# A change to a kernel

A Trainium2 kernel in raw Bass. Each change is traced through the code before it is run; then its result is given, and at the end why.

## The inputs

From the reference program:

~~~python
D_MODEL = 1024
BATCH = 1
SEQ = 512
DEPTH = 1
D_MIX = D_MODEL
A_HEADS = 8
A_HEAD_DIM = 64
A_WIDTH = A_HEADS * A_HEAD_DIM
IDX_HEADS = 8
IDX_DIM = 32
TOPK_MAX = 256
B_HEADS = 8
B_NOPE_DIM = 64
B_ROPE_DIM = 32
B_V_DIM = 64
B_WIDTH = B_HEADS * B_V_DIM
Q_LORA = 256
KV_LORA = 128
ROPE_THETA = 10000.0
Q_BLOCK = 128
DEEPNORM_ALPHA = (2 * DEPTH) ** 0.25
DEEPNORM_BETA = (8 * DEPTH) ** -0.25
LN_EPS = 1e-5
RMS_EPS = 1e-6
IN_SPLITS = (A_WIDTH, A_WIDTH, A_WIDTH, A_WIDTH, IDX_HEADS * IDX_DIM, IDX_DIM, IDX_HEADS,
             Q_LORA, KV_LORA, B_ROPE_DIM, B_WIDTH)
D_IN = sum(IN_SPLITS)
kernel_name = "hymba_dsa_mla_deepnorm_layer"
_drawn_inputs = setup_inputs
def setup_inputs(seed: int = 0) -> dict:
    key = jax.random.key(seed)
    ks = jax.random.split(key, 10)
    x = jax.random.normal(ks[0], (BATCH, SEQ, D_MODEL), jnp.float32)
    positions = jnp.broadcast_to(jnp.arange(SEQ, dtype=jnp.int32), (BATCH, SEQ))
    col_scale = jnp.concatenate([
        jnp.ones((2 * A_WIDTH,), jnp.float32),
        jnp.full((A_WIDTH,), DEEPNORM_BETA, jnp.float32),
        jnp.ones((D_IN - 3 * A_WIDTH,), jnp.float32)])
    w_in = jax.random.normal(ks[1], (DEPTH, D_MODEL, D_IN), jnp.float32) * (D_MODEL ** -0.5) * col_scale
    q_norm_g = 1.0 + 0.01 * jax.random.normal(ks[2], (DEPTH, Q_LORA), jnp.float32)
    w_uq = jax.random.normal(ks[3], (DEPTH, Q_LORA, B_HEADS * (B_NOPE_DIM + B_ROPE_DIM)), jnp.float32) * (Q_LORA ** -0.5)
    kv_norm_g = 1.0 + 0.01 * jax.random.normal(ks[4], (DEPTH, KV_LORA), jnp.float32)
    ukv_scale = jnp.concatenate([jnp.ones((B_NOPE_DIM,), jnp.float32),
                                 jnp.full((B_V_DIM,), DEEPNORM_BETA, jnp.float32)])
    w_ukv = (jax.random.normal(ks[5], (DEPTH, KV_LORA, B_HEADS, B_NOPE_DIM + B_V_DIM), jnp.float32)
             * (KV_LORA ** -0.5) * ukv_scale).reshape(DEPTH, KV_LORA, B_HEADS * (B_NOPE_DIM + B_V_DIM))
    w_out = jax.random.normal(ks[6], (DEPTH, D_MIX, D_MODEL), jnp.float32) * (D_MIX ** -0.5) * DEEPNORM_BETA
    ln_g = 1.0 + 0.01 * jax.random.normal(ks[7], (DEPTH, D_MODEL), jnp.float32)
    ln_b = 0.01 * jax.random.normal(ks[8], (DEPTH, D_MODEL), jnp.float32)
    return {"x": x, "positions": positions, "w_in": w_in, "q_norm_g": q_norm_g,
            "w_uq": w_uq, "kv_norm_g": kv_norm_g, "w_ukv": w_ukv, "w_out": w_out,
            "ln_g": ln_g, "ln_b": ln_b}
def setup_inputs(seed=0):
    import zlib
    import numpy as np
    out = dict(_drawn_inputs(seed))
    spreads = {}
    factors = {'q_norm_g': 8.0, 'w_uq': 3.33, 'kv_norm_g': 8.0, 'ln_g': 5.73, 'ln_b': 5.982}
    for name, (base, spread) in spreads.items():
        noise = np.random.default_rng([zlib.crc32(name.encode()), seed]).standard_normal(out[name].shape)
        drawn = base * np.exp(spread * noise) if base else spread * noise
        out[name] = __import__('jax').numpy.asarray(drawn.astype(out[name].dtype))
    for name, factor in factors.items():
        out[name] = (out[name] * factor).astype(out[name].dtype)
    return out
~~~

## The kernel

This version passes the check below. Parts that the changes do not touch are left out, as marked.

~~~python
import numpy as np
import concourse.bass as bass
from concourse import mybir
from contextlib import ExitStack
P = 128
SEQ, D_MODEL = 512, 1024
TT = SEQ // P
KT = D_MODEL // P
A_HEADS, A_DIM = 8, 64
A_WIDTH = A_HEADS * A_DIM
IDX_HEADS, IDX_DIM = 8, 32
TOP_K = min(256, SEQ // 4)
# ... lines 13 to 16 left out
ALPHA = 2 ** 0.25
LN_EPS, RMS_EPS = 1e-5, 1e-6
BANK = 512
FREQ_A, FREQ_B = A_DIM // 2, ROPE_D // 2
NEG = -3.0e38
TAKEN = -3.3e38
def build(nc, x, xT, positions, pos_row, freqs, w_in, q_norm_g, w_uq, kv_norm_g, w_ukv, w_out, ln_g, ln_b, out):
# ... lines 24 to 27 left out
    N_LAT = Q_LORA + KV_LORA + ROPE_D
# ... lines 29 to 31 left out
    G_IDX, G_LAT, G_Q, G_K, G_V, G_GA, G_GB = range(7)
# ... lines 33 to 44 left out
    LOADS = [None if q in SPLIT_LOADS else w_cols(*FRONT[2 * q], FRONT[2 * q][1] + 2) for q in range(KT)]
    LOADS += [w_cols(g, 2 * q, 2 * q + 2) for g in range(G_Q, NG) for q in range(KT // 2)]
    C_UQN = 2 * len(LOADS)
# ... lines 48 to 50 left out
    C_UKN = 2 * len(LOADS)
# ... lines 52 to 54 left out
    LOADS += [(w_out_v[:, k], BANK) for k in range(KT)]
    RING = 8
# ... lines 57 to 59 left out
    def loaded(c):
        q = c // 2
        return 16 * sum(2 if r in SPLIT_LOADS and r >= 2 else 1 for r in range(q % RPAIR, q + 1, RPAIR))
# ... lines 63 to 69 stand in the diff
    NPASS = 2 * TT
    BLOCKS = [(0, 3), (1, 2)]
    A_RANK = [v for block in BLOCKS for v in block]
    BLOCK_UNITS = 2 * HEADS
    TURN_RANK = [0, 1, 2, 3]
    def unit(u):
        if u < NU_A:
            n, r = divmod(u, BLOCK_UNITS)
            v, h = BLOCKS[n][r % 2], r // 2
        else:
            v, h = divmod(u, HEADS)
        m = ORDER[v % TT]
        return v, m, h, (m + 1) * P
    def turned_at(u):
        return [w for w, mine in ((u - A_T_LAG, range(NU_A)), (u - T_LAG, range(NU_A, NU))) if w in mine]
    def place_of(u):
        n, r = divmod(u, BLOCK_UNITS)
        start = PLACES[n][r % 2][r // 2 % 5]
        return start, start + unit(u)[3] * 4 / 1024
    def last_user(u):
# ... lines 90 to 96 stand in the diff
    G_AFTER = [turned_at(TURN_AT[i])[-1] for i in range(TT)]
    slots = []
    for u in range(NU):
        if not by_blocks(u):
            slots.append(u)
# ... lines 102 to 109 stand in the diff
    base = -(-nc.sbuf_base // 64) * 64
    def sb(name, kib, shape, dt=f32):
        return nc.alloc_sbuf_tensor_at(name, shape, dt, offset=base + int(kib * 1024))
# ... lines 113 to 116 left out
    w_hi = sb("w_hi", 32, [P, RING, BANK], f32r)
    w_lo = sb("w_lo", 48, [P, RING, BANK], f32r)
    wo_hi = sb("wo_hi", 32, [P, KT, 2, BANK], f32r)
    w_raw = sb("w_raw", 64, [P, RING, BANK])
# ... lines 121 to 128 stand in the diff
    ik_lo = sb("ik_lo", 88, [P, SEQ], f32r)
    latT_hi = sb("latT_hi", 80, [P, QL_T + 1, SEQ], f32r)
    latT_lo = sb("latT_lo", 86, [P, QL_T + 1, SEQ], f32r)
    oT0 = sb("oT0", 80, [P, 2, KT, P], f32r)
    wo_early = sb("wo_early", 80, [P, 2, 2, BANK])
    tmp = sb("tmp", 94, [P, 2, BANK])
    qpe_blk = sb("qpe_blk", 94, [P, B_HEADS, TT, ROPE_D])
    y = sb("y", 94, [P, D_MODEL])
# ... lines 137 to 151 left out
    kbT = sb("kbT", 114, [B_QK, B_HEADS, SEQ])
    kb_hi = sb("kb_hi", 154, [B_QK, B_HEADS, 2 * P], f32r)
# ... lines 154 to 162 stand in the diff
    lat_tok = sb("lat_tok", 143, [P, TT, N_LAT])
    gate = sb("gate", 138, [P, TT, D_MODEL])
    warm = sb("warm", 154, [P, P])
# ... lines 166 to 173 stand in the diff
    probsT = [sb(f"probsT{u}", place_of(u)[0], [P, unit(u)[3]]) for u in range(NU_A)]
    causal = sb("causal", 194, [P, SEQ])
    score = sb("score", 196, [P, (2 + 3 + 4) * P])
    trig = sb("trig", 200.5, [P, 2, TT, FREQ_B])
    ident = sb("ident", 202, [P, P])
    kpe_tok = sb("kpe_tok", 202.5, [P, TT, ROPE_D])
    small = sb("small", 203, [P, 256])
    pos_i = sb("pos_i", 204, [P, TT], i32)
    freq_sb = sb("freq_sb", 204.25, [P, 2 + FREQ_B])
    kpe_blk = sb("kpe_blk", 204.5, [P, TT, ROPE_D])
    def wo_lo(k, half):
        return wo_lo_a[:, (C_OUT + 2 * k + half) % RING] if k < KT // 2 else wo_lo_b[:, k - KT // 2, half]
# ... lines 186 to 201 left out
    with ExitStack() as ctx:
        ps = ctx.enter_context(nc.psum_tensor("ps", [P, 8, BANK], f32))
        acc, side = ps[:, 0:4], ps[:, 4:8]
        ps_o, ps_y, ps_s, ps_pT = ps[:, 0:2], ps[:, 2:4], ps[:, 4:6], ps[:, 6:8]
        def sem(name):
            return ctx.enter_context(nc.semaphore(name))
# ... lines 208 to 210 left out
        pos_loaded, norm_g_loaded, ln_loaded = sem("pos_loaded"), sem("norm_g_loaded"), sem("ln_loaded")
        early_loaded = [sem(f"early_loaded{i}") for i in range(2)]
        raw_b_loaded = [sem(f"raw_b_loaded{i}") for i in range(KT // 2)]
        xres_loaded = [sem(f"xres_loaded{i}") for i in range(2)]
# ... lines 215 to 226 left out
        acc_read = [sem(f"acc_read{i}") for i in range(4)]
# ... lines 228 to 240 left out
        q_hi_ready, k_hi_ready = sem("q_hi_ready"), sem("k_hi_ready")
        bias_ready = sem("bias_ready")
# ... lines 243 to 250 stand in the diff
        ob_ps_read = sem("ob_ps_read")
        o_ps_read, gate_a_scaled, gate_a_turned = sem("o_ps_read"), sem("gate_a_scaled"), sem("gate_a_turned")
        rinv_a_ready = sem("rinv_a_ready")
        oT_hi_ready, oT_lo_ready = sem("oT_hi_ready"), sem("oT_lo_ready")
        out_ps_ready, out_ps_read, y_ready = sem("out_ps_ready"), sem("out_ps_read"), sem("y_ready")
# ... lines 256 to 261 left out
        F_LOGIT = F_IK + 1
        LOGITS = [(m, (h,)) for m in (2, 3) for h in range(IDX_HEADS)] + [(1, (h, h + 4)) for h in range(4)]
        LOGITS_USED = [sum(len(heads) for m, heads in LOGITS[:i + 1]) for i in range(len(LOGITS))]
        F_LAT = F_LOGIT + len(LOGITS)
# ... lines 266 to 270 left out
        A_END = A_VB + TT
# ... lines 272 to 277 left out
        ACC_LAST = [last_seen(range(A_END), b) - (2 if b == 0 else 0) for b in range(4)]
        SIDE_LAST = [last_seen(range(F_END), b) for b in range(4)]
        def wait_chunk_used(eng, c):
            g, k = divmod(c, KT)
            if c < N_MIXED - 1:
                eng.wait_ge(chunk_used, c + 1)
            elif c == N_MIXED - 1:
                eng.wait_ge(acc_ready, TT)
            elif c < 2 * KT - 1:
                eng.wait_ge(chunk_used, c)
            elif c == 2 * KT - 1:
                eng.wait_ge(side_ready, TT)
            elif k < KT - 1:
                eng.wait_ge(chunk_used, (KT - 1) * g + k + 1)
            else:
                eng.wait_ge(acc_ready, TT * (ACC_GROUP[g] + 1))
# ... lines 294 to 298 left out
        def wait_tok(eng, g, m):
            if g == G_LAT:
                eng.wait_ge(side_read[m], 2)
            else:
                eng.wait_ge(acc_read[m], acc_seen(TT * ACC_GROUP[g] + m) + 2)
        def low_part(eng, src, dst, h):
# ... lines 305 to 311 stand in the diff
        def by_dve(u):
            return u < NU_A and u % 2 == 0
        def wait_copied(eng, u):
            n = sum(by_dve(w) for w in range(u + 1))
            if by_dve(u):
                eng.wait_ge(probsT_copied_dve, n)
            else:
                eng.wait_ge(probsT_copied, u + 1 - n - sum(by_blocks(w) for w in range(u + 1)))
        def copy_free(eng, u):
            if u < NU_A:
# ... lines 322 to 335 stand in the diff
                return gate[:, m, 0:A_WIDTH].rearrange("p (a b) -> p a b", a=4)
            return gate[:, :, A_WIDTH + m * P:A_WIDTH + (m + 1) * P]
        def oa_bank(v):
            return (ps_o, ps_y)[A_RANK.index(v) // 2][:, A_RANK.index(v) % 2]
        def oT_low(eng, i, b):
            dst = (oT0, oT1)[i % 2]
            n = SPLIT_ORDER.index((i, b))
            eng.wait_ge(oT_hi_ready, n + 1)
            if n > 0:
                eng.wait_ge(oT_lo_ready, n)
            eng.tensor_tensor(dst[:, 1, 4 * b:4 * b + 4, :], oT_src(i, b), dst[:, 0, 4 * b:4 * b + 4, :],
                              ALU.subtract).then_inc(oT_lo_ready, 1)
# ... lines 348 to 353 left out
        def _(sp):
            def load(q):
                if q >= RPAIR:
                    sp.wait_ge(w_lo_ready, 2 * (q - RPAIR) + 2)
                s = 2 * (q % RPAIR)
                if q in SPLIT_LOADS:
                    for c in (2 * q, 2 * q + 1):
                        g, k = FRONT[c]
                        src, n = w_cols(g, k, k + 1)
# ... lines 363 to 365 left out
                else:
                    src, n = LOADS[q]
# ... lines 368 to 402 left out
            sp.wait_ge(q_low_ready, A_HEADS)
            for a in range(P // SQ):
                place(a, kbT[NOPE:B_QK, 0:1, :], kpe_blk, kpe_placed)
            def load_early(k):
                if k >= KT // 2 + 2:
                    sp.wait_ge(wo_hi_ready, 2 * WO_ORDER.index(k - 2) + 2)
                sp.dma_start(wo_early[:, k % 2], w_out_v[:, k]).then_inc(early_loaded[k % 2], 16)
            for k in range(1, KT // 2):
                load(C_OUT // 2 + k)
            sp.wait_ge(acc_ready, A_VB)
            sp.wait_ge(kpe_placed, 16 * P // SQ)
            sp.dma_start(kbT[NOPE:B_QK, 1:B_HEADS, :],
                         kbT[NOPE:B_QK, 0:1, :].broadcast_to([ROPE_D, B_HEADS - 1, SEQ])).then_inc(kpe_copied, 16)
            load_early(KT // 2)
            sp.wait_ge(qpe_blocked, TT)
            load(C_OUT // 2)
            for a in range(P // SQ):
                place(a, qbT[NOPE:B_QK, :, :], qpe_blk[:, :, :, :].rearrange("p h m t -> p (h m) t"), qpe_placed)
            sp.wait_ge(acc_ready, A_END)
            for k in range(KT // 2 + 1, KT):
                load_early(k)
# ... lines 424 to 447 stand in the diff
            pool.memset(warm[:, :], 0.0).then_inc(warm_ready, 1)
# ... lines 449 to 467 left out
            def rotate_first_keys():
# ... lines 469 to 473 left out
                src, t1, t2 = (v.rearrange("p (a f) -> p a f", a=2)
# ... lines 475 to 516 left out
            for m in range(TT):
# ... lines 518 to 523 left out
                src, t1, t2 = (v.rearrange("p (h a f) -> p h a f", a=2, f=FREQ_B)
# ... lines 525 to 574 left out
            def root(i):
                pool.wait_ge(var_ready, i + 1)
                pool.tensor_tensor(rstd, aggr[:, 2:3], minus_half[:, 0:1], ALU.pow).then_inc(rstd_ready, 1)
            def split_queries():
                t = slice(ORDER[PARTS_OF % TT] * P, (ORDER[PARTS_OF % TT] + 1) * P)
                hi = qb_parts[:, :, SEQ - P:SEQ]
                pool.wait_ge(scores_ready, NU_A + HEADS)
# ... lines 582 to 588 left out
            def split_keys(h):
                keys = slice(0, 2 * P)
                pool.wait_ge(scores_ready, NU_A + HEADS + h + 1)
# ... lines 592 to 594 left out
            pool.wait_ge(pv_done, NU_A)
            split_queries()
            for h in range(HEADS // 2):
                split_keys(h)
# ... lines 599 to 607 stand in the diff
            pool.tensor_tensor(y_last[:, cols], y_last[:, cols], lnb[:, cols], ALU.add).then_inc(last_ready, 1)
        @block.scalar
        def _(act):
# ... lines 611 to 627 left out
            def evac_group(g):
# ... lines 629 to 635 left out
                if g == G_LAT:
                    for m in range(TT):
# ... lines 638 to 641 left out
                        src = side[:, m, front_cols(G_LAT, m).stop - front_cols(G_LAT, m).start - N_LAT:][:, 0:N_LAT]
# ... lines 643 to 658 left out
            def relu_unit(i):
                m, heads = LOGITS[i]
                n, N = F_LOGIT + i, len(heads) * (m + 1) * P
# ... lines 662 to 672 left out
            def high_parts(src, dst, i, done):
                for a in range(2):
                    rows = slice(A_DIM * a, A_DIM * (a + 1))
# ... lines 676 to 720 left out
            def exp_unit(u):
                N = unit(u)[3]
# ... lines 723 to 725 left out
            for first, dst in ((A_QN, qbT), (A_KN, kbT)):
                for p in range(4):
                    act.wait_ge(acc_ready, first + p + 1)
                    act.activation(dst[0:NOPE, 2 * p, :], acc[0:NOPE, p], ACT.Copy).then_inc(acc_read[p], 1)
# ... lines 730 to 732 left out
            def copy_vb(m):
                act.wait_ge(acc_ready, A_VB + m + 1)
                act.activation(vb[:, m, :], acc[:, m], ACT.Copy).then_inc(acc_read[m], 2)
            def copy_probsT(u):
                N = unit(u)[3]
                act.wait_ge(transposed, slot_of[u] + 1)
                dst = copy_free(act, u)
# ... lines 740 to 746 stand in the diff
                if i == 0 and b == 0:
                    act.wait_ge(wo_hi_ready, 2 * KT)
                if i >= 2 and b == 0:
                    act.wait_ge(out_ps_ready, 2 * (i - 1))
                if b == 0:
                    act.wait_ge(o_ps_read, TURN_RANK.index(i) + 1)
                else:
                    act.wait_ge(ob_ps_read, i + 1)
                act.activation((oT0, oT1)[i % 2][:, 0, 4 * b:4 * b + 4, :], oT_src(i, b), ACT.Copy).then_inc(oT_hi_ready, 1)
            def turn_gate(i):
                n = slot_of[i,]
                act.wait_ge(transposed, n + 1)
                act.activation(gate[:, ORDER[i], 0:A_WIDTH], ps_pT[:, n % 2], ACT.Copy).then_inc(gate_a_turned, 1)
            for u in range(NU + T_LAG):
# ... lines 761 to 768 left out
                for t in range(1, TT - 1):
                    if u == HIGH_AT[t]:
                        copy_oT_hi(t, 0)
                if 2 <= u < A_HALF_AT:
# ... lines 773 to 776 left out
                if u == HIGH_AT[0]:
                    copy_oT_hi(0, 0)
# ... lines 779 to 788 stand in the diff
            act.wait_ge(last_centred, 1)
            act.wait_ge(rstd_ready, TT)
            act.activation(y_last[:, cols], y_last[:, cols], ACT.Copy, scale=rstd).then_inc(last_scaled, 1)
            act.wait_ge(last_ready, 1)
            act.dma_start(out[ORDER[TT - 1] * P:(ORDER[TT - 1] + 1) * P, cols], y_last[:, cols]).then_inc(stored, 16)
        @block.vector
        def _(dve):
# ... lines 796 to 862 left out
            for m in range(TT):
                wait_tok(dve, G_LAT, m)
                for j, (a, b) in enumerate(((0, Q_LORA), (Q_LORA, Q_LORA + KV_LORA))):
                    src = lat_tok[:, m, a:b]
# ... lines 867 to 885 left out
            for i, (m, heads) in enumerate(LOGITS):
                N = (m + 1) * P
# ... lines 888 to 932 left out
            def mask_unit(u):
                v, m, h, N = unit(u)
                a = v < TT
                bias = spans[m - 1] if a and m > 0 else causal[:, SEQ - N:SEQ]
                scale = (A_DIM if a else B_QK) ** -0.5
                dve.wait_ge(scores_ready, u + 1)
# ... lines 939 to 945 stand in the diff
                                       scalar=3.0e38, op0=ALU.add, op1=ALU.min,
                                       accum_out=neg_max[:, u % 8:u % 8 + 1]).then_inc(masked_ready, 1)
            for first, dst in ((A_QN, qbT), (A_KN, kbT)):
                for p in range(4):
                    dve.wait_ge(acc_ready, first + p + 1)
                    V.tensor_copy(dst[0:NOPE, 2 * p + 1, :], acc[NOPE:P, p]).then_inc(acc_read[p], 1)
                if first == A_QN:
                    for u in range(2):
                        mask_unit(u)
            def copy_probsT(u):
                dve.wait_ge(transposed, slot_of[u] + 1)
                V.tensor_copy(copy_free(dve, u), ps_pT[:, slot_of[u] % 2, 0:unit(u)[3]]).then_inc(probsT_copied_dve, 1)
            def row_sums_a(n):
                dve.wait_ge(probs_ready, BLOCK_UNITS * (n + 1))
                if n > 0:
                    dve.wait_ge(gate_a_scaled, 2 * n)
                V.reciprocal(rinv_a, row_sum[:, BLOCK_UNITS * n:BLOCK_UNITS * (n + 1)]).then_inc(rinv_a_ready, 1)
            def gate_oaT(v):
                half = gate[:, ORDER[v], 0:A_WIDTH]
                dve.wait_ge(gate_a_turned, TURN_RANK.index(v) + 1)
                dve.wait_ge(pv_done, BLOCK_UNITS * (A_RANK.index(v) // 2 + 1))
                V.tensor_tensor(half, oa_bank(v), half, ALU.mult).then_inc(o_ps_read, 1)
            def normalise_b(u):
                N, c = unit(u)[3], sum_col(u)
                dve.wait_ge(probs_ready, u + 1)
                if by_blocks(u):
# ... lines 972 to 986 stand in the diff
                    for p in range(4):
                        wait_tok(dve, G_GB, p)
                dve.wait_ge(pv_done, NU_A + HEADS * (i + 1))
                V.tensor_tensor(oT_src(i, 1), ps_o[:, i % 2].rearrange("p (a b) -> p a b", a=4), oT_src(i, 1),
                                ALU.mult).then_inc(ob_ps_read, 1)
            def ln_residual(i, b):
                cols, v = PIECES[i][b], held(i, b)
                src = out_ps(i, b)
                if b == 0:
                    dve.wait_ge(xres_loaded[i % 2], 16 * (i // 2 + 1))
                    if 0 < i < TT - 1:
                        dve.wait_ge(stored, 32 * i)
                dve.wait_ge(out_ps_ready, 2 * i + b + 1)
                V.scalar_tensor_tensor(out=v, in0=x_res[:, i % 2, cols], scalar=ALPHA, in1=src,
                                       op0=ALU.mult, op1=ALU.add).then_inc(out_ps_read, 1)
                dve.wait_ge(out_ps_read, 2 * i + b + 1)
                n = BANK if i < TT - 1 else BANK // 2
                for a in range((cols.stop - cols.start) // n):
                    at = 6 * (cols.start // n + a)
                    step(V.bn_stats(stats[:, at:at + 6], v[:, a * n:(a + 1) * n]))
            def ln_stats(i):
                dve.wait_ge(dve_step, count[0])
                after(V.bn_aggr(aggr[:, 0:2], stats[:, 0:12 if i < TT - 1 else 24]))
                V.tensor_scalar(aggr[:, 2:3], aggr[:, 1:2], LN_EPS, None, ALU.add).then_inc(var_ready, 1)
            def ln_centre(i, b):
                cols, v = PIECES[i][b], held(i, b)
                if i == 0 and b == 0:
                    dve.wait_ge(ln_loaded, 32)
                ins = V.scalar_tensor_tensor(out=v, in0=v, scalar=aggr[:, 0:1], in1=lng[:, cols], op0=ALU.subtract, op1=ALU.mult)
                if i == TT - 1 and b == 2:
                    ins.then_inc(last_centred, 1)
                else:
                    step(ins)
            def ln_scale(i, b):
                cols, v = PIECES[i][b], y_of(i)
                dve.wait_ge(dve_step, count[0])
                dve.wait_ge(rstd_ready, i + 1)
# ... lines 1024 to 1033 stand in the diff
                if u == NU_A + 1:
                    row_sums_a(1)
                if u >= 2:
                    mask_unit(u)
                if by_blocks(u - T_LAG):
                    turn_blocks(u - T_LAG)
# ... lines 1040 to 1052 left out
                for t in range(1, TT - 1):
                    if u == HIGH_AT[t] + 1:
                        oT_low(V, t, 0)
                for t in range(TT - 2):
# ... lines 1057 to 1076 stand in the diff
                    ln_residual(t, b)
                ln_stats(t)
                for b in pieces if t < TT - 1 else (2, 0, 1):
                    ln_centre(t, b)
                for b in pieces if t < TT - 1 else (0, 1):
                    ln_scale(t, b)
        @block.tensor
        def _(pe):
            mm = nc.tensor.matmul
# ... lines 1086 to 1089 left out
            def front_bank(g, m):
                cols = front_cols(g, m)
                return (acc if g == G_IDX else side)[:, m, 0:cols.stop - cols.start]
            def mixed_chunks():
                for step in range(N_MIXED + LO_LAG):
# ... lines 1095 to 1102 left out
                    if c >= 0:
# ... lines 1104 to 1106 left out
                        for m in front_tiles(g):
                            t, cols = slice(m * P, (m + 1) * P), front_cols(g, m)
# ... lines 1109 to 1114 left out
            def latent_chunks():
                for c in range(N_MIXED, 2 * KT):
# ... lines 1117 to 1119 left out
                    for m in range(TT):
                        t, cols = slice(m * P, (m + 1) * P), front_cols(G_LAT, m)
# ... lines 1122 to 1156 left out
            def idx_transposes(n):
# ... lines 1158 to 1162 left out
                bank = fill(n)
# ... lines 1164 to 1171 left out
            def idx_logits(i):
                banks = [fill(F_LOGIT + i + b) for b in range(4)]
                m, rounds = LOGITS[i][0], len(LOGITS[i][1])
                N, t = (m + 1) * P, slice((m - 1) * P, m * P)
# ... lines 1176 to 1178 left out
                for a in range(rounds):
                    for j, (x, y) in enumerate(((iq_hi, ik_hi), (iq_hi, ik_lo), (iq_lo, ik_hi))):
                        for b in range(4):
                            h = LOGITS[i + b][1][a]
                            rows = slice(IDX_DIM * (h % 4), IDX_DIM * (h % 4 + 1))
# ... lines 1184 to 1186 left out
            def lat_transposes():
                pe.wait_ge(lat_normed, 2 * TT)
                for t in range(QL_T + 1):
                    bank = fill(F_LAT + t)
# ... lines 1191 to 1224 left out
            for p in range(4):
                pe.wait_ge(acc_read[p], acc_seen(A_QN + p))
                for t in range(QL_T):
                    s, cols = (C_UQN + t) % RING, slice(p * P, (p + 1) * P)
# ... lines 1229 to 1231 left out
            def scores(u):
                v, m, h, N = unit(u)
# ... lines 1234 to 1268 left out
            for p in range(4):
                pe.wait_ge(acc_read[p], acc_seen(A_KN + p))
                s, cols = C_UKN % RING, slice(p * P, (p + 1) * P)
                products(acc[:, p], ((w_hi[:, s, cols], latT_hi[:, QL_T, :]), (w_hi[:, s, cols], latT_lo[:, QL_T, :]),
                                     (w_lo[:, s, cols], latT_hi[:, QL_T, :])), True, True).then_inc(acc_ready, 1)
            def values_b(n):
                m, j = divmod(n, 3)
                if j == 0:
                    pe.wait_ge(acc_read[m], acc_seen(A_VB + m))
# ... lines 1278 to 1282 left out
            def slot(n):
                if n < 2:
                    pe.wait_ge(side_read[2 + n], SIDE_LAST[2 + n])
                elif not isinstance(slots[n - 2], int):
                    pe.wait_ge(gate_a_turned, TURN_RANK.index(slots[n - 2][0]) + 1)
                else:
                    wait_copied(pe, slots[n - 2])
                return ps_pT[:, n % 2]
            def transposes(u):
# ... lines 1292 to 1340 stand in the diff
                                ins.then_inc(pv_done, 1)
            def gate_transposes(i):
                m = ORDER[i]
                bank = slot(slot_of[i,])
                pe.wait_ge(gate_a_scaled, A_RANK.index(i) + 1)
                for j in range(4):
                    ins = nc.tensor.transpose(bank[:, j * P:(j + 1) * P], gate[:, m, j * P:(j + 1) * P], ident[:, :])
                ins.then_inc(transposed, 1)
            def out_products(i, a, z):
                last, steps = i == TT - 1, out_steps(i)
                for n in range(a, z):
                    b, k, j = steps[n]
                    first, final = n == steps.index((b, 0, 0)), n == steps.index((b, KT - 1, 2))
                    cols = PIECES[i][b]
                    half, wcols = cols.start // BANK, slice(cols.start % BANK, cols.start % BANK + cols.stop - cols.start)
                    if b == 0 and j in (0, 2) and k in (0, KT // 2):
                        pe.wait_ge((oT_hi_ready, None, oT_lo_ready)[j], SPLIT_ORDER.index((i, int(k > 0))) + 1)
                    if i == 0 and n in (0, 3 * KT):
                        pe.wait_ge(w_lo_ready, C_OUT + (KT if n == 0 else 2 * KT))
                    if first:
                        if last:
                            if b < 2:
                                pe.wait_ge(masked_ready, NU)
                            else:
# ... lines 1365 to 1390 stand in the diff
                for n, at_u in enumerate(VB_AT):
                    if u == at_u:
                        values_b(n)
# ... lines 1394 to 1415 stand in the diff
FIRST_KEYS_AT = 19
PET_AT = [12, 12, 12, 12]
WO_ORDER = (1, 3, 4, 0, 2, 5, 6, 7)
VB_AT = [2, 2, 2, 4, 4, 6, 6, 8, 10, 14, 16, 18]
TURN_AT = [28, 36, 38, 44]
# ... lines 1421 to 1427 stand in the diff
def kernel(**inputs):
    import concourse.bacc as bacc
# ... lines 1430 to 1461 left out
~~~

## The check

Each version is built for the chip and then run in the instruction-level simulator with its race detector on. The run must end, and the outputs must be finite and agree with the reference within bounds. A version can fail by a data race, a semaphore race, a deadlock, NaN or inf, wrong values, a read of memory that it has not written, or a refusal by the build. The simulator fills memory that was never written with NaN and refuses most reads of bytes that still belong to an earlier tile.

## Change 1, to the kernel above

~~~diff
--- before.py
+++ after.py
@@ -63,7 +63,7 @@
     ACC_GROUP = {g: n for n, g in enumerate((G_IDX, G_Q, G_K, G_V, G_GA, G_GB))}
     ORDER = [3, 2, 1, 0]
     SQ = 32
-    TURNED = 2 * TT - 2
+    TURNED = (TT + 1, TT + 2, TT + 3)
     HEADS = A_HEADS
     NU_A = TT * HEADS
     NU = 2 * NU_A
@@ -90,7 +90,9 @@
         a, b = place_of(u)
         return max([w for w in range(u) if place_of(w)[0] < b and a < place_of(w)[1]], default=None)
     def by_blocks(u):
-        return unit(u)[0] == TURNED
+        return unit(u)[0] in TURNED
+    def block_count(u):
+        return sum(by_blocks(w) for w in range(u + 1))
     def sum_col(u):
         v, m, h, N = unit(u)
         return HEADS * (A_RANK.index(v) if v < TT else v) + h
@@ -102,8 +104,7 @@
         for i in range(TT):
             if u == G_AFTER[i]:
                 slots.append((i,))
-    SPLIT_ORDER = [(0, 0), (0, 1), (1, 0), (1, 1), (2, 0), (3, 0), (2, 1), (3, 1)]
-    OUT_AT = [NU_A + HEADS * (i + 1) + OT_AT + 2 for i in range(TT)]
+    SPLIT_ORDER = [(0, 0), (0, 1), (1, 0), (2, 0), (1, 1), (3, 0), (2, 1), (3, 1)]
     PIECES = [[slice(0, BANK), slice(BANK, D_MODEL)]] * (TT - 1) + [[slice(0, BANK), slice(BANK, BANK + BANK // 2),
                                                                     slice(BANK + BANK // 2, D_MODEL)]]
     slot_of = {x: n for n, x in enumerate(slots)}
@@ -121,8 +122,8 @@
     wo_lo_a = sb("wo_lo_a", 64, [P, RING, BANK], f32r)
     qpe_tok = sb("qpe_tok", 76, [P, TT, B_HEADS * ROPE_D])
     x_res = sb("x_res", 178, [P, 2, D_MODEL])
-    lng = sb("lng", 186, [P, D_MODEL])
-    lnb = sb("lnb", 190, [P, D_MODEL])
+    lng = sb("lng", 88, [P, D_MODEL])
+    lnb = sb("lnb", 196, [P, D_MODEL])
     iq_hi = sb("iq_hi", 80, [P, 2, SEQ - P], f32r)
     iq_lo = sb("iq_lo", 83, [P, 2, SEQ - P], f32r)
     ik_hi = sb("ik_hi", 86, [P, SEQ], f32r)
@@ -154,9 +155,8 @@
     kb_parts = sb("kb_parts", 114, [B_QK, B_HEADS, SEQ], f32r)
     qb_parts = sb("qb_parts", 0, [B_QK, B_HEADS, SEQ], f32r)
     PARTS_OF = NPASS - 2
-    NB = (ORDER[TURNED % TT] + 1) * P // SQ // 4
-    turn_st = sb("turn_st", 170, [P, 4, HEADS, NB, SQ])
-    turn_pT = sb("turn_pT", 162, [P, 4, HEADS, NB, SQ])
+    turn_st = {v: sb(f"turn_st{v}", kib, [P, 4, HEADS, ORDER[v % TT] + 1, SQ]) for v, kib in zip(TURNED, (182, 174, 186))}
+    turn_pT = {v: sb(f"turn_pT{v}", kib, [P, 4, HEADS, ORDER[v % TT] + 1, SQ]) for v, kib in zip(TURNED, (162, 162, 190))}
     relu = sb("relu", 130, [P, 4, BANK])
     vb = sb("vb", 130, [P, TT, B_HEADS * V_DIM])
     idx_tok = sb("idx_tok", 138, [P, TT, N_IDX])
@@ -166,8 +166,7 @@
     va = sb("va", 154, [P, TT, A_WIDTH])
     qaT = sb("qaT", 162, [P, A_HEADS, SEQ], f32r)
     oT1 = sb("oT1", 24, [P, 2, KT, P], f32r)
-    probsT_b = [sb(f"probsT_b{j}", kib, [P, BANK]) for j, kib in enumerate((162, 164, 166, 168, 170, 172, 174, 176, 88, 90, 196, 198))]
-    short_b = [sb(f"short_b{n}", 88 + n / 2, [P, unit(NU - HEADS + n)[3]]) for n in range(HEADS)]
+    probsT_b = [sb(f"probsT_b{j}", kib, [P, BANK]) for j, kib in enumerate((162, 164, 166, 168, 170, 172, 174, 176))]
     probs = sb("probs", 16, [P, NPROBS, BANK])
     trig_tmp = sb("trig_tmp", 178, [P, 2, TT * FREQ_B])
     rope_tmp = sb("rope_tmp", 114, [P, 2, TT, (IDX_HEADS + 1) * IDX_DIM])
@@ -243,8 +242,8 @@
         scores_ready, masked_ready, probs_ready = sem("scores_ready"), sem("masked_ready"), sem("probs_ready")
         transposed, probsT_copied, probsT_copied_dve = sem("transposed"), sem("probsT_copied"), sem("probsT_copied_dve")
         pv_done = sem("pv_done")
-        sums_b_ready, scaled_b, blocks_turned, blocks_placed = (sem("sums_b_ready"), sem("scaled_b"), sem("blocks_turned"),
-                                                                sem("blocks_placed"))
+        sums_b_ready, scaled_b, blocks_turned = sem("sums_b_ready"), sem("scaled_b"), sem("blocks_turned")
+        blocks_placed = {v: sem(f"blocks_placed{v}") for v in TURNED}
         qb_hi_ready, qb_low_ready = sem("qb_hi_ready"), sem("qb_low_ready")
         kb_hi_ready, kb_low_ready = sem("kb_hi_ready"), sem("kb_low_ready")
         rinv_ready, normalised = sem("rinv_ready"), sem("normalised")
@@ -305,7 +304,7 @@
             rows, low = slice(A_DIM * (h % 2), A_DIM * (h % 2 + 1)), slice(A_DIM * (1 - h % 2), A_DIM * (2 - h % 2))
             return eng.tensor_tensor(dst[low, h, :], src[rows, h // 2, :], dst[rows, h, :], ALU.subtract)
         def out_ps(i, b):
-            bank = (ps_s[:, 0], ps_s[:, 1], ps_o[:, 0])[b] if i == TT - 1 else ps_y[:, b]
+            bank = (ps_s[:, 0], ps_s[:, 1], ps_o[:, 0])[b] if i == TT - 1 else (ps_pT if i == 1 else ps_y)[:, b]
             return bank[:, 0:PIECES[i][b].stop - PIECES[i][b].start]
         def held(i, b):
             return out_ps(i, b) if i == TT - 1 and b < 2 else y_of(i)[:, PIECES[i][b]]
@@ -322,14 +321,17 @@
                 if last_user(u) is not None:
                     eng.wait_ge(pv_done, HEADS * (last_user(u) // HEADS + 1))
                 return probsT[u][:, :]
-            if u >= NU - HEADS:
-                eng.wait_ge(pv_done, NU_A + 2 * HEADS)
-            elif u >= NU_A + len(probsT_b):
-                eng.wait_ge(pv_done, HEADS * ((u - len(probsT_b)) // HEADS + 1))
             return probsT_of(u)
         def probsT_of(u):
-            n = u - (NU - HEADS)
-            return short_b[n][:, :] if n >= 0 else probsT_b[(u - NU_A) % len(probsT_b)][:, 0:unit(u)[3]]
+            return probsT_b[u - NU_A][:, 0:unit(u)[3]]
+        def place_blocks(eng, v, rows):
+            eng.wait_ge(blocks_turned, block_count(HEADS * (v + 1) - 1))
+            if v < NPASS - 1:
+                eng.wait_ge(pv_done, NU_A + HEADS * (v - TT))
+            for c in rows:
+                for a in range(4):
+                    eng.dma_start(turn_pT[v][SQ * c:SQ * (c + 1), a],
+                                  turn_st[v][SQ * a:SQ * (a + 1), c]).then_inc(blocks_placed[v], 16)
         def oT_src(i, b):
             m = ORDER[i]
             if b == 0:
@@ -424,24 +426,30 @@
             sp.wait_ge(scores_ready, NU_A)
             for k in range(KT // 2, KT):
                 sp.dma_start(wo_raw_b[:, k - KT // 2], w_out_v[:, k]).then_inc(raw_b_loaded[k - KT // 2], 16)
-            sp.dma_start(lng[:, :], ln_g.broadcast_to([P, D_MODEL])).then_inc(ln_loaded, 16)
-            sp.dma_start(lnb[:, :], ln_b.broadcast_to([P, D_MODEL])).then_inc(ln_loaded, 16)
-            for i in range(2):
+            def load_rows(i):
                 m = ORDER[i]
-                sp.dma_start(x_res[:, i, :], x[m * P:(m + 1) * P, :]).then_inc(xres_loaded[i], 16)
-            for i, m in enumerate(ORDER):
-                if i == 1:
-                    sp.wait_ge(blocks_turned, HEADS)
-                    sp.wait_ge(pv_done, NU_A + 2 * HEADS)
-                    for c in range(4):
-                        for a in range(4):
-                            sp.dma_start(turn_pT[SQ * c:SQ * (c + 1), a], turn_st[SQ * a:SQ * (a + 1), c]).then_inc(blocks_placed, 16)
+                sp.dma_start(x_res[:, i % 2, :], x[m * P:(m + 1) * P, :]).then_inc(xres_loaded[i % 2], 16)
+            def store_rows(i):
+                m = ORDER[i]
                 for b, cols in enumerate(PIECES[i][0:2]):
                     sp.wait_ge(y_ready, 2 * i + b + 1)
                     sp.dma_start(out[m * P:(m + 1) * P, cols], y_of(i)[:, cols]).then_inc(stored, 16)
-                if i + 2 < TT:
-                    m2 = ORDER[i + 2]
-                    sp.dma_start(x_res[:, i, :], x[m2 * P:(m2 + 1) * P, :]).then_inc(xres_loaded[i], 16)
+            load_rows(0)
+            sp.wait_ge(pv_done, NU_A)
+            sp.dma_start(lng[:, :], ln_g.broadcast_to([P, D_MODEL])).then_inc(ln_loaded, 16)
+            sp.dma_start(lnb[:, :], ln_b.broadcast_to([P, D_MODEL])).then_inc(ln_loaded, 16)
+            place_blocks(sp, TT + 1, range(4))
+            sp.wait_ge(blocks_placed[TT + 1], 16 * 16)
+            load_rows(1)
+            store_rows(0)
+            place_blocks(sp, TT + 2, range(2))
+            sp.wait_ge(blocks_placed[TT + 2], 16 * 16)
+            load_rows(2)
+            place_blocks(sp, TT + 3, range(2))
+            store_rows(1)
+            load_rows(3)
+            for i in (2, 3):
+                store_rows(i)
             sp.wait_ge(stored, 16 * sum(len(pieces) for pieces in PIECES))
         @block.gpsimd
         def _(pool):
@@ -599,9 +607,9 @@
             oT_low(pool, 0, 1)
             for h in range(HEADS // 2, HEADS):
                 split_keys(h)
-            for i in range(1, TT - 2):
-                oT_low(pool, i, 1)
-            for i in range(TT):
+            root(0)
+            oT_low(pool, 1, 1)
+            for i in range(1, TT):
                 root(i)
             cols = PIECES[TT - 1][2]
             pool.wait_ge(last_scaled, 1)
@@ -740,7 +748,7 @@
                 act.activation(dst, ps_pT[:, slot_of[u] % 2, 0:N], ACT.Copy).then_inc(probsT_copied, 1)
             def scale_b(u):
                 N, n = unit(u)[3], u % HEADS
-                act.wait_ge(sums_b_ready, n + 1)
+                act.wait_ge(sums_b_ready, block_count(u))
                 act.activation(probs[:, u % NPROBS, 0:N], probs[:, u % NPROBS, 0:N], ACT.Copy,
                                scale=rinv[:, n:n + 1]).then_inc(scaled_b, 1)
             def copy_oT_hi(i, b):
@@ -779,10 +787,13 @@
                 for t in range(TT):
                     if u == TURN_AT[t]:
                         turn_gate(t)
-                if 0 < i < TT - 1 and j == OT_AT + 1:
-                    copy_oT_hi(i - 1, 1)
-                if u == NU:
-                    copy_oT_hi(TT - 1, 0)
+                for t in range(TT - 2):
+                    if u == GATE_B_AT[t] + 1:
+                        copy_oT_hi(t, 1)
+                if u == PLACE_AT:
+                    place_blocks(act, TT + 2, range(2, 4))
+            copy_oT_hi(TT - 1, 0)
+            place_blocks(act, TT + 3, range(2, 4))
             copy_oT_hi(TT - 2, 1)
             copy_oT_hi(TT - 1, 1)
             cols = PIECES[TT - 1][2]
@@ -939,7 +950,7 @@
                 if u == 0:
                     dve.wait_ge(bias_ready, 1)
                 if by_blocks(u - NPROBS):
-                    dve.wait_ge(blocks_turned, (u - NPROBS) % HEADS + 1)
+                    dve.wait_ge(blocks_turned, block_count(u - NPROBS))
                 elif u >= NPROBS:
                     dve.wait_ge(transposed, slot_of[u - NPROBS] + 1)
                 V.tensor_tensor_reduce(out=probs[:, u % NPROBS, 0:N], in0=ps_s[:, u % 2, 0:N], in1=bias, scale=-scale,
@@ -972,15 +983,17 @@
                     V.reciprocal(rinv[:, u % 8:u % 8 + 1], row_sum[:, c:c + 1]).then_inc(sums_b_ready, 1)
                     return
                 V.reciprocal(rinv[:, u % 8:u % 8 + 1], row_sum[:, c:c + 1]).then_inc(rinv_ready, 1)
-                dve.wait_ge(rinv_ready, u - NU_A + 1 - (HEADS if u >= (TURNED + 1) * HEADS else 0))
+                dve.wait_ge(rinv_ready, u - NU_A + 1)
                 V.tensor_scalar(probs[:, u % NPROBS, 0:N], probs[:, u % NPROBS, 0:N], rinv[:, u % 8:u % 8 + 1], None,
                                 ALU.mult).then_inc(normalised, 1)
             def turn_blocks(u):
-                N, h = unit(u)[3], u % HEADS
-                dve.wait_ge(scaled_b, h + 1)
-                if h == 0:
+                v, m, h, N = unit(u)
+                dve.wait_ge(scaled_b, block_count(u))
+                if h == 0 and v == TT + 2:
                     dve.wait_ge(pv_done, NU_A + HEADS)
-                V.transpose(turn_st[:, :, h].rearrange("p c j t -> p j c t"),
+                if h == 0 and v == TT + 3:
+                    dve.wait_ge(blocks_placed[TT + 1], 16 * 16)
+                V.transpose(turn_st[v][:, :, h].rearrange("p c j t -> p j c t"),
                             probs[:, u % NPROBS, 0:N].rearrange("p (j c t) -> p j c t", c=4, t=SQ)).then_inc(blocks_turned, 1)
             def gate_obT(i):
                 if i == 0:
@@ -1024,10 +1037,9 @@
                 V.scalar_tensor_tensor(out=v[:, cols], in0=held(i, b), scalar=rstd, in1=lnb[:, cols],
                                        op0=ALU.mult, op1=ALU.add).then_inc(y_ready, 1)
             def ln_schedule(t):
-                u = OUT_AT[t]
-                return [(u + 6, lambda: ln_residual(t, 0)), (u + 8, lambda: ln_residual(t, 1)), (u + 9, lambda: ln_stats(t)),
-                        (u + 9, lambda: ln_centre(t, 0)), (u + 10, lambda: ln_centre(t, 1)),
-                        (u + 10, lambda: ln_scale(t, 0)), (u + 11, lambda: ln_scale(t, 1))]
+                takes = (lambda: ln_residual(t, 0), lambda: ln_residual(t, 1), lambda: ln_stats(t), lambda: ln_centre(t, 0),
+                         lambda: ln_centre(t, 1), lambda: ln_scale(t, 0), lambda: ln_scale(t, 1))
+                return list(zip(LN_AT[t], takes))
             for u in range(NU):
                 if u - NORM_LAG >= NU_A:
                     normalise_b(u - NORM_LAG)
@@ -1057,20 +1069,22 @@
                     for at_u, take in ln_schedule(t):
                         if at_u == u:
                             take()
-                if 0 < i < TT - 1 and j == OT_AT:
-                    gate_obT(i - 1)
+                for t in range(TT - 2):
+                    if u == GATE_B_AT[t]:
+                        gate_obT(t)
+            for u in range(NU, NU + T_LAG):
+                if u - NORM_LAG < NU:
+                    normalise_b(u - NORM_LAG)
+                turn_blocks(u - T_LAG)
             late = [take for at_u, take in ln_schedule(TT - 3) if at_u >= NU]
-            for u in range(NU - NORM_LAG, NU):
-                normalise_b(u)
-            for take in late[:-2]:
+            oT_low(V, TT - 1, 0)
+            late[0]()
+            gate_obT(TT - 2)
+            oT_low(V, TT - 2, 1)
+            for take in late[1:]:
                 take()
-            oT_low(V, TT - 1, 0)
-            for take in late[-2:]:
-                take()
-            for t in range(TT - 2, TT):
-                gate_obT(t)
-            for t in range(TT - 2, TT):
-                oT_low(V, t, 1)
+            gate_obT(TT - 1)
+            oT_low(V, TT - 1, 1)
             for t in range(TT - 2, TT):
                 pieces = range(len(PIECES[t]))
                 for b in pieces:
@@ -1292,49 +1306,44 @@
                 v, m, h, N = unit(u)
                 bank = slot(slot_of[u])
                 pe.wait_ge(*((probs_ready, u + 1) if u < NU_A else
-                             (normalised, u - NU_A + 1 - (HEADS if u >= (TURNED + 1) * HEADS else 0))))
+                             (normalised, u - NU_A + 1)))
                 for j in range(m + 1):
                     ins = nc.tensor.transpose(bank[:, j * P:(j + 1) * P], probs[:, u % NPROBS, j * P:(j + 1) * P], ident[:, :])
                 ins.then_inc(transposed, 1)
-            def outputs(u):
-                v, m, h, N = unit(u)
-                if v < TT:
-                    if u % HEADS < HEADS - 1:
-                        return
-                    if u % BLOCK_UNITS == HEADS - 1:
-                        for b in range(2):
-                            bank = 2 * (u // BLOCK_UNITS) + b
-                            pe.wait_ge(acc_read[bank], ACC_LAST[bank])
-                        for t in range(TT):
-                            wait_tok(pe, G_V, t)
-                    for w in (u - 7, u - 6, u - 3, u - 2):
-                        v, m, h, N = unit(w)
+            def outputs_a(u):
+                if u % HEADS < HEADS - 1:
+                    return
+                if u % BLOCK_UNITS == HEADS - 1:
+                    for b in range(2):
+                        bank = 2 * (u // BLOCK_UNITS) + b
+                        pe.wait_ge(acc_read[bank], ACC_LAST[bank])
+                    for t in range(TT):
+                        wait_tok(pe, G_V, t)
+                for w in (u - 7, u - 6, u - 3, u - 2):
+                    v, m, h, N = unit(w)
+                    for a in range(2):
+                        wait_copied(pe, w + 2 * a)
+                    for j in range(m + 1):
                         for a in range(2):
-                            wait_copied(pe, w + 2 * a)
-                        for j in range(m + 1):
-                            for a in range(2):
-                                ins = mm(oa_bank(v)[A_DIM * a:A_DIM * (a + 1), h // 2 * P:(h // 2 + 1) * P],
-                                         va[:, j, (h + a) * A_DIM:(h + a + 1) * A_DIM],
-                                         probsT[w + 2 * a][:, j * P:(j + 1) * P], start=(j == 0), stop=(j == m))
-                                if j == m:
-                                    ins.then_inc(pv_done, 1)
-                    return
-                if h < HEADS - 1 or v == NPASS - 2:
-                    return
-                for w in range(u - (2 * HEADS if v == NPASS - 1 else HEADS) + 1, u, 2):
-                    v, m, h, N = unit(w)
+                            ins = mm(oa_bank(v)[A_DIM * a:A_DIM * (a + 1), h // 2 * P:(h // 2 + 1) * P],
+                                     va[:, j, (h + a) * A_DIM:(h + a + 1) * A_DIM],
+                                     probsT[w + 2 * a][:, j * P:(j + 1) * P], start=(j == 0), stop=(j == m))
+                            if j == m:
+                                ins.then_inc(pv_done, 1)
+            def outputs_b(v):
+                for w in range(HEADS * v, HEADS * (v + 1), 2):
+                    _, m, h, N = unit(w)
                     i = v - TT
                     if h == 0:
                         pe.wait_ge(*((o_ps_read, TURN_RANK.index(A_RANK[i]) + 1) if i < 2 else (ob_ps_read, i - 1)))
-                    if v == TURNED:
-                        if h == 0:
-                            pe.wait_ge(blocks_placed, 16 * 16)
-                    else:
+                        if v in TURNED:
+                            pe.wait_ge(blocks_placed[v], 16 * 16)
+                    if v not in TURNED:
                         for a in range(2):
                             wait_copied(pe, w + a)
                     for j in range(m + 1):
                         for a in range(2):
-                            pT = turn_pT[:, :, h + a, j] if v == TURNED else probsT_of(w + a)[:, j * P:(j + 1) * P]
+                            pT = turn_pT[v][:, :, h + a, j] if v in TURNED else probsT_of(w + a)[:, j * P:(j + 1) * P]
                             ins = mm(ps_o[A_DIM * a:A_DIM * (a + 1), i % 2, h // 2 * P:(h // 2 + 1) * P],
                                      vb[:, j, (h + a) * V_DIM:(h + a + 1) * V_DIM], pT, start=(j == 0), stop=(j == m))
                             if j == m:
@@ -1365,26 +1374,24 @@
                                 pe.wait_ge(ob_ps_read, TT - 1)
                         elif i == 0:
                             pe.wait_ge(o_ps_read, TURN_RANK.index(A_RANK[2 + b]) + 1)
+                        elif i == 1:
+                            pe.wait_ge(gate_a_turned, TT)
+                            wait_copied(pe, NU_A + HEADS - 1)
                         else:
-                            pe.wait_ge(out_ps_read, 2 * i - 1 + b)
+                            pe.wait_ge(out_ps_read, b + 1)
                     o, w = ((0, wo_hi[:, k, half]), (0, wo_lo(k, half)), (1, wo_hi[:, k, half]))[j]
                     ins = mm(out_ps(i, b), oT[i % 2][:, o, k, :], w[:, wcols], start=first, stop=final)
                     if final:
                         ins.then_inc(out_ps_ready, 1)
             oT = (oT0, oT1)
             NSTEP = 6 * KT
-            per = NSTEP // HEADS
-            for u in range(NU + PV_LAG):
-                if 2 <= u < NU:
+            for u in range(NU):
+                if u >= 2:
                     scores(u)
-                if 0 <= u - A_HALF_AT < 8:
-                    out_products(0, 3 * (u - A_HALF_AT), 3 * (u - A_HALF_AT + 1))
-                if 0 <= u - OUT_AT[0] - 2 < 6:
-                    out_products(0, 3 * KT + 4 * (u - OUT_AT[0] - 2), 3 * KT + 4 * (u - OUT_AT[0] - 1))
-                if 0 <= u - OUT_AT[1] < HEADS:
-                    out_products(1, per * (u - OUT_AT[1]), per * (u - OUT_AT[1] + 1))
-                if 0 <= u - OUT_AT[2] < 6:
-                    out_products(2, 4 * (u - OUT_AT[2]), 4 * (u - OUT_AT[2] + 1))
+                for i, first, per, a, z in FILL:
+                    n = a + per * (u - first)
+                    if a <= n < z:
+                        out_products(i, n, min(n + per, z))
                 for w in turned_at(u):
                     if not by_blocks(w):
                         transposes(w)
@@ -1394,22 +1401,25 @@
                 if u == TURN_AT[0]:
                     gate_transposes(0)
                 if 0 <= u - A_PV_LAG < NU_A:
-                    outputs(u - A_PV_LAG)
-                if u - PV_LAG >= NU_A:
-                    outputs(u - PV_LAG)
+                    outputs_a(u - A_PV_LAG)
+                for i in range(TT - 2):
+                    if u == PV_AT[i]:
+                        outputs_b(TT + i)
                 for t in range(1, TT):
                     if u == TURN_AT[t]:
                         gate_transposes(t)
             last_first, last_all = 3 * KT // 2, 3 * KT * len(PIECES[TT - 1])
+            out_products(1, NSTEP - 6, NSTEP)
+            outputs_b(NPASS - 2)
             out_products(TT - 1, 0, last_first)
+            outputs_b(NPASS - 1)
             out_products(TT - 2, NSTEP // 2, NSTEP)
             out_products(TT - 1, last_first, last_all)
 NWARM = 9
 LO_LAG = 1
-T_LAG, PV_LAG = 3, 5
+T_LAG = 3
 NORM_LAG = 2
 NPROBS = 4
-OT_AT = 4
 POS_ROWS_AT, Q_TURN_AT, K_TURN_AT = 6, 19, 23
 ROWS_AT, Q_HIGH_AT, K_HIGH_AT = 2, 3, 2
 Q_LOW_AT = 45
@@ -1421,7 +1431,12 @@
 GATE_AT = [28, 37, 39, 45]
 A_T_LAG, A_PV_LAG = 3, 5
 A_HALF_AT = 40
-HIGH_AT = [35, 50, 57]
+HIGH_AT = [35, 46, 54]
+PV_AT = [44, 57]
+GATE_B_AT = [44, 58]
+PLACE_AT = 59
+LN_AT = [(52, 54, 55, 55, 56, 57, 58), (63, 64, 65, 65, 66, 66, 67)]
+FILL = [(0, 40, 3, 0, 24), (0, 48, 4, 24, 48), (1, 48, 2, 0, 12), (1, 54, 6, 12, 24), (2, 56, 5, 0, 24), (1, 61, 6, 24, 42)]
 Q_ROTATE_AT = [32, 35, 38, 41]
 PLACES = [[(24, 26, 28, 30, 88), (92, 92.5, 93, 201, 201.5)],
           [(30, 24, 25.5, 27, 28.5), (91, 88, 89, 92, 93)]]
~~~

### Trace

1. Hunks in order.
 - `TURNED` becomes (5, 6, 7); `by_blocks` tests membership and `block_count` is new.
 - `SPLIT_ORDER` is permuted and `OUT_AT` removed.
 - `lng` moves to 88 KiB and `lnb` to 196; `x_res` stays at 178.
 - `turn_st` and `turn_pT` become dicts at (182, 174, 186) and (162, 162, 190). `probsT_b` shrinks to 8 places and `short_b` goes.
 - `blocks_placed` becomes one semaphore per pass.
 - `out_ps(1, b)` moves to `ps_pT`.
 - `copy_free` loses waits; `place_blocks` is added.
 - SP gets a new order of row loads, placements and stores.
 - Pool takes `root(0)` before `oT_low(pool, 1, 1)`.
 - Act's `scale_b` waits on `block_count`, and Act issues placements.
 - DVE's waits in `mask_unit`, `normalise_b` and `turn_blocks` change, with `LN_AT` and a new tail.
 - PE gets `outputs_a`, `outputs_b`, `FILL` and a new tail.

2. Units and shapes. NU_A = 32 and NU = 64. Pass 4 is units 32..39 (N 512), pass 5 is 40..47 (384), pass 6 is 48..55 (256), pass 7 is 56..63 (128). `turn_st[5]` holds 4·8·3·32·4 = 12288 B, `turn_st[6]` 8192 B, `turn_st[7]` 4096 B. The ranges in KiB are therefore st5 182–194, st6 174–182, st7 186–190, pT5 162–174, pT6 162–170 and pT7 190–194.

3. Is the block turn itself right? The transpose gives st[32a+t, c, h, j, s] = probs[32a+s, 128j+32c+t]. `place_blocks` moves partitions 32a.. of c to partitions 32c.. at a. PE then reads `turn_pT[v][:, :, h + a, j]`, which is [128, 4, 32], or 128 queries. The layout agrees. Each pass has 4·4 DMAs, 256 increments, and the wait is `16 * 16`. In passes 6 and 7 SP gives 128 and Act gives 128, so only all of them meet 256.

4. Can the counts stall DVE? At u = 43 DVE runs `normalise_b(41)`, `mask_unit(43)` and `turn_blocks(40)`, which waits `scaled_b` 1. The sum for unit 40 was given at u = 42. A middle trip, u = 51, turns 48 with `block_count(48)` = 9. The tail u = 64..66 turns 61..63, ending at 24, and normalises 62 and 63. The counts are consistent.

5. Transpose slots: `TURN_AT[3]` = 44 makes `G_AFTER[3]` = 41, now a block unit. The slot is still appended after 39, so unit 39 is n = 42 and (3,) is n = 43. PE does 39 at u = 42 and the gate at u = 44, the same order. `out_ps(1, b)` then takes `ps_pT` after `pe.wait_ge(gate_a_turned, TT)` and `wait_copied(pe, 39)`, whose value is 40 − 16 = 24, exactly Act's 16 + 8 copies. Both banks are drained.

6. Does FILL cover every step? i = 0: 0..24 at u 40..47, then 24..48 at 48..53. i = 1: 0..12, 12..24 at 54 and 55, 24..42 at 61..63, and 42..48 in the tail. i = 2: 0..24 at 56..60, the rest in the tail. The body of `out_steps` is left out, so its exact order is not shown. i = 2 reuses `ps_y` after `pe.wait_ge(out_ps_read, b + 1)`, which `ln_residual(0, b)` gives at DVE 52 and 54.

7. Moved constants. `lng` 88–92 and `lnb` 196–200 lie over A-side `probsT` places and `score` (196–200.5). SP loads them after `sp.wait_ge(pv_done, NU_A)`, by which point every A mask, transpose copy and PV product is finished. The former B users, `probsT_b` 8..11 and `short_b`, are gone. `ln_centre` waits `ln_loaded` 32. That move closes.

8. `turn_pT[5]` over `probsT_b` 0..5: `place_blocks` waits `pv_done` 40, and PE runs `outputs_b(4)` at u = 44, raising 32 to 40. `turn_st[5]` at 182–194 covers `x_res[1]` (182–186), but `load_rows(1)` follows `sp.wait_ge(blocks_placed[TT + 1], 16 * 16)`. The older owners of 182–194 are in left-out lines. `turn_st[7]` and `turn_pT[7]` lie inside st5's bytes, and `dve.wait_ge(blocks_placed[TT + 1], 16 * 16)` precedes pass 7's first turn.

9. `turn_st[6]` at 174–182: who else owns those bytes? `probsT_b[6]` and `probsT_b[7]` take 174–178, freed by DVE's `wait_ge(pv_done, NU_A + HEADS)`. `x_res` starts at 178 with 4096 B per row slot, so `x_res[:, 0, :]` is 178–182. The c stride of `turn_st[6]` is 8·2·32·4 = 2048 B, so c = 2 is 178–180 and c = 3 is 180–182. They share all 4 KiB of `x_res[0]`.

10. Is `x_res[0]` idle when `turn_st[6]` is written? SP calls `load_rows(0)` after `scores_ready` NU_A, raising `xres_loaded[0]`. The only consumer of that semaphore is `dve.wait_ge(xres_loaded[i % 2], 16 * (i // 2 + 1))` in `ln_residual`. `LN_AT[0]` places `ln_residual(0, 0)` at u = 52 and `(0, 1)` at 54. `turn_blocks(48)` runs at u = 48 + T_LAG = 51. Before it DVE has waited `scaled_b` 9 and `pv_done` 40, and neither follows the completion of that DMA.

 Could another wait carry the DMA's completion to DVE? SP itself never waits `xres_loaded[0]`. It goes on to `pv_done`, `lng`, `lnb` and the placement of pass 5, and the Trainium skill's DMA page says issue on one queue does not order completions. DVE does not wait for `blocks_placed[5]` either before that turn: its only wait on it precedes pass 7's first turn. The DMA's write and the DVE transpose's write to 178–182 are unordered: a data race.

11. The values are wrong as well. If the load lands early, turns 48 and 49 (h = 0, 1) overwrite x_res columns 0..127 of the first half by u = 52, since the turn stands before the LN call in the loop. By u = 54 four heads are overwritten in the second half (c = 3). `ln_residual(0, 0)` adds transposed probabilities in place of x for rows of m = 3. The values stay finite. `sp.wait_ge(blocks_placed[TT + 2], 16 * 16)` protects only `load_rows(2)`.

12. Remaining places. oT high order is (0,0) at 35, (0,1) at 45, (1,0) at 46, (2,0) at 54, (1,1) at 59, then (3,0), (2,1), (3,1), which matches `SPLIT_ORDER`. Act's placement at 59 waits `blocks_turned` 16 (DVE 58) and `pv_done` 48 (PE 57), and PE 57 waits only on pass 5's placement by SP. No cycle appears. `out_ps_ready` rises in order: 1 and 2 for i = 0, 3 and 4 for i = 1, then i = 2 and the last.

13. Weighing. The overlap of `turn_st[6]` with live `x_res[0]` holds on every schedule. The unordered pair, the row-load DMA against the DVE transpose at u = 51, is met before the spoiled residual could reach a comparison. The race detector should report it first, with wrong values behind it.

Verdict before the run: it fails with a data race (chance of passing: 4 in 100).

### Result

The version failed with a data race.

~~~text
RaceCondition: Single-core race (core 0)
WRITE(turn_st6_93) without proper synchronization with prior op WRITE(x_res_59) that updates xres_loaded0 to 16, but this WRITE only waited on xres_loaded0 >= 0. The prior op is SDMA packets on HWDGE queue of SP (qSPDynamicHW) engines 0,1,2,3,4,5,6,7,8,9,10,11,12,13,14,15 (#79 on engine 0).
Prior Instruction I-294 :  SP DMACopy out=[dt.float32@x_res_59_set:[[2048, 128], [1, 1024]]] in=[dt.float32@in_x_set+393216:[[1024, 128], [1, 1024]]] queue=qSPDynamicHW mode=Copy oob_is_err=True cce_op=AluOpType.bypass single_packet=False ant_dge_precooked=True  update:S[xres_loaded0]+=16
Current Instruction I-2209 : DVE StreamTranspose wait:S[pv_done]>=40 out=[dt.float32@turn_st6_93_set:[[2048, 128], [32, 2], [512, 4], [1, 32]]] in=[dt.float32@probs_115_set:[[2048, 128], [1, 256]]]  update:S[blocks_turned]++1
~~~

## Trying a fix

Steps 9 to 11 found it: `turn_st6_93` at 174 shares 178–182 with `x_res_59`. I-2209 waits only `pv_done` 40, while I-294 raises `xres_loaded0`. Waiting there would still destroy rows needed until u = 54, so pass 6 needs other bytes: 186–194, once pass 5 is placed.

~~~diff
--- before.py
+++ after.py
@@ -156,6 +156,6 @@
     qb_parts = sb("qb_parts", 0, [B_QK, B_HEADS, SEQ], f32r)
     PARTS_OF = NPASS - 2
-    turn_st = {v: sb(f"turn_st{v}", kib, [P, 4, HEADS, ORDER[v % TT] + 1, SQ]) for v, kib in zip(TURNED, (182, 174, 186))}
-    turn_pT = {v: sb(f"turn_pT{v}", kib, [P, 4, HEADS, ORDER[v % TT] + 1, SQ]) for v, kib in zip(TURNED, (162, 162, 190))}
+    turn_st = {v: sb(f"turn_st{v}", kib, [P, 4, HEADS, ORDER[v % TT] + 1, SQ]) for v, kib in zip(TURNED, (182, 186, 174))}
+    turn_pT = {v: sb(f"turn_pT{v}", kib, [P, 4, HEADS, ORDER[v % TT] + 1, SQ]) for v, kib in zip(TURNED, (162, 162, 170))}
     relu = sb("relu", 130, [P, 4, BANK])
     vb = sb("vb", 130, [P, TT, B_HEADS * V_DIM])
@@ -992,5 +992,4 @@
                 if h == 0 and v == TT + 2:
                     dve.wait_ge(pv_done, NU_A + HEADS)
-                if h == 0 and v == TT + 3:
                     dve.wait_ge(blocks_placed[TT + 1], 16 * 16)
                 V.transpose(turn_st[v][:, :, h].rearrange("p c j t -> p j c t"),
~~~

Among the printed tiles, `turn_st[6]` now overlaps only `turn_st[5]`, whose readers are awaited before u = 51. `turn_st[7]` at 174–178 follows `pv_done` 40; `turn_pT[7]` at 170–174 follows `pv_done` 48, which SP and Act both await for pass 6. `x_res[:, 0, :]` stays untouched. Pass 5's placement needs 8 turns and `pv_done` 40, both earlier, so the new wait makes no cycle. The left-out owners and the late schedule, not yet reached by the check, are the remaining risk. Chance of passing: 66 in 100.

The patched version passed the check.

The run confirms the new layout in the simulator; the patched version was not run on a chip. It cures the fault. DVE now holds pass 6's first turn, not pass 7's, until pass 5 is placed, giving up that overlap. SP's wait on `blocks_placed[TT + 2]` before `load_rows(2)` no longer guards bytes that the printed tiles share. "Awaited before u = 51" is off: the wait stands inside u = 51, before the write.

## Why change 1 failed

The deciding rule, from the message and the Trainium skill's DMA page: only the full completion count shows that a DMA has landed. Before the change the bytes alone protected the row: the old `turn_st` took 170–178 and ended where `x_res` began.

A chip would be harmed: if the load lands first, turns 48 and 49 spoil columns 0..127 before the residual reads them; if it lands afterwards, it spoils the turned blocks.

The trace in hindsight. The verdict before the run was right. Steps 9 and 10 decided it: the byte overlap, then the absent wait; the message confirms both. Step 11's second fault, the spoiled residual, comes from the same overlap, and the patched version does not have it.

Step 12 is false in "PE 57 waits only on pass 5's placement by SP": `outputs_b(5)` also waits `o_ps_read`, with value `TURN_RANK.index(A_RANK[1]) + 1` = 4. The gate products of all four A passes supply it.

Step 12's order of `out_ps_ready` rests on the left-out `out_steps`. Were all of b = 0 first for i = 2, PE would reach k = 4 at u = 58 and wait there for the high part (2, 1), which needs `outputs_b(NPASS - 2)` from PE's own tail: a deadlock. The patched version keeps `FILL`, and its pass supports the claimed order in the simulator.

To carry over. When a staging buffer is moved or multiplied at fixed SBUF offsets, lay its byte range over each DMA destination that is loaded early and read late, and find what orders that DMA's full completion count before the new write, for example a wait on its semaphore by the writing engine, or by another engine that the writer then waits for. Then ask whether the loaded data is still needed, since a wait alone would not preserve it.
